# Expert weight pipeline rebuilt around a split-ahead queue, with the final expert's unsplit units, row finalisation and closing arithmetic rescheduled

A Trainium2 kernel in Tile, reviewed for correctness before it was run.

## The reference

~~~python
import jax, jax.numpy as jnp
from jax import lax
import numpy as np
D_MODEL = 1024
BATCH = 1
SEQ = 1024
DEPTH = 1
FOURIER_GROUPS = 4
FOURIER_GROUP_DIM = 128
D_FOURIER = FOURIER_GROUPS * FOURIER_GROUP_DIM
D_CONV = D_MODEL
CONV_WIDTH = 3
N_BRANCHES = 2
D_IN_PROJ = D_FOURIER + 3 * D_CONV + N_BRANCHES * D_MODEL
N_EXPERTS = 16
EC_CAPACITY = 2
D_EXPERT = 2048
N_MOD = 6
RMS_EPS = 1e-6
kernel_name = "hybrid_fourier_shortconv_ecmoe_block"
def rms_norm(x, g):
    xf = x.astype(jnp.float32)
    y = xf * lax.rsqrt(jnp.mean(xf * xf, axis=-1, keepdims=True) + RMS_EPS)
    return (y * g.astype(jnp.float32)).astype(x.dtype)
def modulate(h, shift, scale):
    return h * (1 + scale[:, None, :]) + shift[:, None, :]
def fourier_mix(u):
    b, s, _ = u.shape
    ug = u.reshape(b, s, FOURIER_GROUPS, FOURIER_GROUP_DIM).astype(jnp.float32)
    f = jnp.fft.fftn(ug, axes=(1, 3), norm="ortho")
    return jnp.real(f).reshape(b, s, D_FOURIER).astype(u.dtype)
def centred_conv3(u, w):
    s = u.shape[1]
    up = jnp.pad(u, ((0, 0), (1, 1), (0, 0)))
    return up[:, 0:s] * w[0] + up[:, 1:s + 1] * w[1] + up[:, 2:s + 2] * w[2]
def expert_choice_moe(h, w_router, b_router, w_gate_e, w_up_e, w_down_e):
    b, s, d = h.shape
    cap = EC_CAPACITY * s // N_EXPERTS
    logits = jnp.einsum('bsd,de->bse', h, w_router).astype(jnp.float32) + b_router.astype(jnp.float32)
    probs = jax.nn.softmax(logits, axis=-1)
    vals, idx = lax.top_k(jnp.swapaxes(probs, 1, 2), cap)
    xe = jax.vmap(lambda hb, ib: hb[ib])(h, idx)
    a = jnp.einsum('becd,edf->becf', xe, w_gate_e)
    u = jnp.einsum('becd,edf->becf', xe, w_up_e)
    y = jnp.einsum('becf,efd->becd', jax.nn.silu(a) * u, w_down_e)
    y = y * vals[..., None].astype(y.dtype)
    return jax.vmap(lambda yb, ib: jnp.zeros((s, d), yb.dtype).at[ib.reshape(-1)].add(yb.reshape(-1, d)))(y, idx)
def setup_inputs(seed: int = 0) -> dict:
    key = jax.random.key(seed)
    ks = jax.random.split(key, 20)
    f32 = jnp.float32
    nrm = lambda k, shape, scale: (jax.random.normal(k, shape, f32) * scale).astype(f32)
    D = D_MODEL
    return {
        "x": nrm(ks[0], (BATCH, SEQ, D), 1.0),
        "c": nrm(ks[1], (BATCH, D), 1.0),
        "w_ada": nrm(ks[2], (DEPTH, D, N_MOD * D), 0.5 * D ** -0.5),
        "b_ada": nrm(ks[3], (DEPTH, N_MOD * D), 0.02),
        "g_norm_mix": 1.0 + nrm(ks[4], (DEPTH, D), 0.02),
        "w_in": nrm(ks[5], (DEPTH, D, D_IN_PROJ), D ** -0.5),
        "b_gate": nrm(ks[6], (DEPTH, N_BRANCHES * D), 0.02),
        "w_fourier": nrm(ks[7], (DEPTH, D_FOURIER, D), D_FOURIER ** -0.5),
        "w_conv": nrm(ks[8], (DEPTH, CONV_WIDTH, D_CONV), CONV_WIDTH ** -0.5),
        "w_conv_out": nrm(ks[9], (DEPTH, D_CONV, D), D_CONV ** -0.5),
        "w_o": nrm(ks[10], (DEPTH, D, D), D ** -0.5),
        "g_norm_moe": 1.0 + nrm(ks[11], (DEPTH, D), 0.02),
        "w_router": nrm(ks[12], (DEPTH, D, N_EXPERTS), D ** -0.5),
        "b_router": nrm(ks[13], (DEPTH, N_EXPERTS), 0.01),
        "w_gate_e": nrm(ks[14], (DEPTH, N_EXPERTS, D, D_EXPERT), D ** -0.5),
        "w_up_e": nrm(ks[15], (DEPTH, N_EXPERTS, D, D_EXPERT), D ** -0.5),
        "w_down_e": nrm(ks[16], (DEPTH, N_EXPERTS, D_EXPERT, D), D_EXPERT ** -0.5),
        "g_final": 1.0 + nrm(ks[17], (D,), 0.02),
    }
def reference(x, c, w_ada, b_ada, g_norm_mix, w_in, b_gate, w_fourier, w_conv, w_conv_out, w_o,
              g_norm_moe, w_router, b_router, w_gate_e, w_up_e, w_down_e, g_final):
    D = D_MODEL
    c_act = jax.nn.silu(c)
    for l in range(DEPTH):
        mod = jnp.einsum('bd,dm->bm', c_act, w_ada[l]) + b_ada[l]
        shift_m, scale_m, gate_m, shift_f, scale_f, gate_f = jnp.split(mod, N_MOD, axis=-1)
        h = modulate(rms_norm(x, g_norm_mix[l]), shift_m, scale_m)
        p = jnp.einsum('bsd,dk->bsk', h, w_in[l])
        o1 = D_FOURIER
        o2 = o1 + D_CONV
        o3 = o2 + D_CONV
        o4 = o3 + D_CONV
        u_f = p[..., :o1]
        v, b_g, c_g = p[..., o1:o2], p[..., o2:o3], p[..., o3:o4]
        g_logits = p[..., o4:] + b_gate[l]
        gate_a = jax.nn.sigmoid(g_logits[..., :D])
        gate_b = jax.nn.sigmoid(g_logits[..., D:])
        y_a = jnp.einsum('bsk,kd->bsd', fourier_mix(u_f), w_fourier[l])
        y_b = jnp.einsum('bsk,kd->bsd', b_g * centred_conv3(c_g * v, w_conv[l]), w_conv_out[l])
        z = gate_a * y_a + gate_b * y_b
        mix_out = jnp.einsum('bsd,de->bse', z, w_o[l])
        x = x + gate_m[:, None, :] * mix_out
        h2 = modulate(rms_norm(x, g_norm_moe[l]), shift_f, scale_f)
        moe_out = expert_choice_moe(h2, w_router[l], b_router[l], w_gate_e[l], w_up_e[l], w_down_e[l])
        x = x + gate_f[:, None, :] * moe_out
    return rms_norm(x, g_final)
_drawn_inputs = setup_inputs
def setup_inputs(seed=0):
    import zlib
    import numpy as np
    out = dict(_drawn_inputs(seed))
    spreads = {}
    factors = {'b_ada': 2.846,
     'g_norm_mix': 7.05,
     'b_gate': 8.0,
     'g_norm_moe': 53.294,
     'b_router': 64.0,
     'g_final': 8.56,
     'w_fourier': 3.914}
    for name, (base, spread) in spreads.items():
        noise = np.random.default_rng([zlib.crc32(name.encode()), seed]).standard_normal(out[name].shape)
        drawn = base * np.exp(spread * noise) if base else spread * noise
        out[name] = __import__('jax').numpy.asarray(drawn.astype(out[name].dtype))
    for name, factor in factors.items():
        out[name] = (out[name] * factor).astype(out[name].dtype)
    return out
~~~

## The kernel before

This version passed the check below.

Parts that the change does not touch are left out, as marked.

~~~python
import numpy as np
import concourse.bass as bass
import concourse.tile as tile
from concourse import mybir
F32 = mybir.dt.float32
F32R = mybir.dt.float32r
BF16 = mybir.dt.bfloat16
I32 = mybir.dt.int32
AF = mybir.ActivationFunctionType
OP = mybir.AluOpType
AX = mybir.AxisListType
PSUM = bass.MemoryType.PSUM
P = 128
D = 1024
S = 1024
KD = D // P
ST = S // P
NE = 16
DE = 2048
EPS = 1e-6
CAP = 2 * S // NE
STEPS1 = [(4 * i, 4) for i in range(15)]
NJS = 60
NRA, NRB, NRC, NWO = 7, 4, 1, 6
NWS, NWB = 3, 6
NSH = 0
NCMP = 2
FIN = ((10, 0), (8, 2), (6, 4), (4, 6))
def host_tables():
# ... lines 30 to 48 left out
    f["dfto"] = (np.sin(ang) * nrm)[:, 0:64]
    seg, col, parts = {}, 0, []
    for k, v in f.items():
        seg[k] = (col, col + v.shape[1])
        col += v.shape[1]
        parts.append(np.asarray(v, np.float32))
    s = np.arange(512)[:, None]
    k = np.arange(512)[None, :]
    ang = 2 * np.pi * ((s * k) % 1024) / 1024
    idx = np.zeros((P, 4), np.int64)
    r = np.arange(64)
    for pr in range(2):
        for h in range(2):
            g = 2 * pr + h
            idx[64 * h + r, 2 * pr] = g * 128 + r
            idx[64 * h + r, 2 * pr + 1] = g * 128 + (128 - r) % 128
    js = [np.arange(4) << (30 - 2 * (i + 1)) for i in range(15)]
# ... lines 66 to 69 left out
SEG, TF, TCOS, TSIN, TIDX = host_tables()
class Block:
    def __init__(self, tc, io, out, dbg=None):
# ... lines 73 to 76 left out
        self.dbg = dbg or {}
    def split(self, hi, lo, src):
        a = self.nc.scalar.activation(hi, src, AF.Copy).ins
        self.last = a, self.nc.vector.tensor_tensor(lo, src, hi, op=OP.subtract).ins
        return self.last[1]
    def seg(self, name):
        a, b = SEG[name]
        return self.io["tf"][:, a:b]
    def mm3(self, outs, lhs, rhs, first=True, last=True):
        nc = self.nc
        lh, ll = lhs
# ... lines 88 to 96 left out
    def ramp(self, pool, tmp):
# ... lines 98 to 100 left out
        hf = pool.tile([P, KD, 512], F32, name="hf")
        hg = pool.tile([P, 4, 512], F32, name="hg")
        A = self.cpool.tile([P, KD], F32, name="scale")
        B = self.cpool.tile([P, KD], F32, name="shift")
        def load_x(t):
            x = tmp.tile([P, D], F32, name="x", bufs=4)
            nc.sync.dma_start(out=x, in_=io["x"][0, t * P:(t + 1) * P, :])
            return x
        def norm(x):
            sq = tmp.tile([P, D], BF16, name="sq")
            ss = pool.tile([P, 1], F32, name="ss", bufs=4)
            nc.scalar.activation(sq, x, AF.Square, accum_out=ss)
            rs = self.rstd(pool, ss, "x")
            d = pool.tile([P, P], F32, name="diag", bufs=4)
            nc.vector.tensor_scalar(d, self.ident, rs, None, op0=OP.mult)
            return x, d
        def turn(xs, k):
            ps = self.pss.tile([P, 512], F32, name="sm")
# ... lines 119 to 121 left out
        def load_ada(h):
            ws = []
            for k in range(KD):
                w = self.ld.tile([P, 2, 512], F32, name="ld")
# ... lines 126 to 128 left out
        def ada(h):
            acc = tmp.tile([P, 2, 512], F32, name="acc", bufs=2)
# ... lines 131 to 137 left out
        def modulation(h, acc):
            ps = self.pss.tile([P, 512], F32, name="sm")
# ... lines 140 to 161 left out
        def split_w(i, h, a):
            hi = self.wsp.tile([P, 4, P], F32R, name="wh")
            lo = self.wsp.tile([P, 4, P], F32R, name="wl")
# ... lines 165 to 181 left out
        pn = [[self.pab.tile([P, 512], F32, name=n) for n in ("pa", "pb", "pc")] for _ in range(2)]
# ... lines 183 to 198 left out
        for k in range(4):
            t1 = self.wsum.tile([P, 512], F32, name="s")
# ... lines 201 to 205 left out
        for k in range(4, 8):
            h22 = pool.tile([P, 512], F32, name="h22")
# ... lines 208 to 218 left out
        pn = [self.pab.tile([P, 512], F32, name=n) for n in ("pa", "pb")]
# ... lines 220 to 223 left out
        return hf, hg
    def sums(self, hf, hg):
        nc = self.nc
        b = self.B
# ... lines 228 to 234 left out
    def load_pair(self, i, halves=(0, 1)):
# ... lines 236 to 240 left out
        for h in halves:
            if h not in r:
                r[h] = self.ld.tile([P, 4, 256], F32, name="ld")
                nc.sync.dma_start(out=r[h], in_=self.io["w_in"][0, 512 * h:512 * h + 512, c0:c0 + 256]
                                  .rearrange("(k p) n -> p k n", p=P))
    def split_pair(self, i):
# ... lines 247 to 251 left out
        def sp(x):
            hi = self.wsp.tile([P, 4, P], F32R, name="wh")
            lo = self.wsp.tile([P, 4, P], F32R, name="wl")
            self.split(hi, lo, x)
            return hi, lo
        def tt(x, y, op):
            o = self.wsum.tile([P, 4, P], F32, name="s")
# ... lines 259 to 275 left out
    def project(self, i, c12, c21, c22):
        nc = self.nc
        w = self.split_pair(i)
        B = self.B
        pa = self.pab.tile([P, 512], F32, name="pa")
        pb = self.pab.tile([P, 512], F32, name="pb")
        pc = self.pab.tile([P, 512], F32, name="pc")
        p1 = self.p15.tile([P, 512], F32, name="p1")
        p5 = self.p15.tile([P, 512], F32, name="p5")
# ... lines 285 to 301 left out
    def fold_u(self, g, p0, p1):
        nc = self.nc
        u1 = self.p15.tile([P, 512], F32, name=("p1", "p5")[g % 2])
        nc.scalar.activation(u1, p1, AF.Copy)
        eo = self.ld.tile([P, D], F32, name="ld")
# ... lines 307 to 312 left out
    def ada_rest(self, pool, q):
        nc = self.nc
        io = self.io
        acc = pool.tile([P, D], F32, name="acc")
# ... lines 317 to 319 left out
        for k in range(KD):
            w = self.ld.tile([P, D], F32, name="ld")
# ... lines 322 to 325 left out
        row = pool.tile([1, D], F32, name="acc")
        for i in range(2):
            ps = self.pss.tile([P, 512], F32, name="sm")
# ... lines 329 to 332 left out
    def conv(self, pool, n, i):
# ... lines 334 to 336 left out
        v = pool.tile([P, 2, S], F32, name="q", bufs=2)
        pa = pair(i, v)
        nc.scalar.activation(v[:, 0, 0:512], pa, AF.Copy)
        cv = pool.tile([P, 2, S + 2], F32, name="cv")
# ... lines 341 to 346 left out
        t = pool.tile([P, 2, S], F32, name="q", bufs=2)
# ... lines 348 to 354 left out
        b = pool.tile([P, 2, S], F32, name="q", bufs=2)
# ... lines 356 to 360 left out
    def gate(self, pool, n, i):
        nc = self.nc
        t = pool.tile([P, 2, S], F32, name="q", bufs=2)
# ... lines 364 to 368 left out
    def fourier(self, pool, tmp):
# ... lines 370 to 372 left out
        rf = tmp.tile([P, b - a], F32, name="rf")
        nc.gpsimd.dma_start(out=rf, in_=io["tf"][:, a:b])
        rr = tmp.tile([P, b - a], F32R, name="rr")
        nc.vector.tensor_copy(rr, rf)
        r = {n: rr[:, SEG[n][0] - a:SEG[n][1] - a] for n in ("alts", "one2", "altk")}
        idx = tmp.tile([P, 4], I32, name="fidx")
        nc.gpsimd.dma_start(out=idx, in_=io["ti"][:, 0:4])
        nmask = tmp.tile([P, 1], F32, name="nmask")
# ... lines 381 to 383 left out
        def load_table(n):
            raws[n] = []
            for i in range(2):
                raw = self.ld.tile([P, 2, 512], F32, name="ld")
                nc.sync.dma_start(out=raw, in_=io[n][256 * i:256 * i + 256, :].rearrange("(k p) n -> p k n", p=P))
                raws[n].append(raw)
        for g in range(4):
            eo = self.ld.tile([P, D], F32, name="ld")
# ... lines 392 to 394 left out
        vl = tmp.tile([P, 4, 96], F32, name="vl")
        rl = tmp.tile([1, 96], F32, name="rl")
# ... lines 397 to 399 left out
        def table(n):
            hi = pool.tile([P, 4, 512], F32R, name=n + "hi")
            lo = pool.tile([P, 4, 512], F32R, name=n + "lo")
# ... lines 403 to 407 left out
        def channel(g):
            pr, h = g // 2, g % 2
            if h == 0:
                vs[pr] = ([tmp.tile([P, 4, P], F32R, name="ve" + x, bufs=2) for x in "hl"],
                          [tmp.tile([P, 4, P], F32R, name="vo" + x, bufs=2) for x in "hl"],
                          [tmp.tile([1, P], F32R, name="row" + x, bufs=2) for x in "hl"])
# ... lines 414 to 416 left out
            eo = self.psm.tile([P, 2, 4, P], F32, name="mm")
# ... lines 418 to 423 left out
            rw = self.pss.tile([P, 512], F32, name="sm")
# ... lines 425 to 431 left out
        def posq(pr):
            vo = vs[pr][1]
            q = self.psm.tile([P, S], F32, name="mm")[:, 0:512]
# ... lines 435 to 437 left out
            qh = pool.tile([P, 512], F32R, name=f"q{pr}h")
            ql = pool.tile([P, 512], F32R, name=f"q{pr}l")
# ... lines 440 to 454 left out
        vlr = [tmp.tile([P, 4, 96], F32R, name="vl" + x) for x in "hl"]
        rlr = [tmp.tile([1, 96], F32R, name="rl" + x) for x in "hl"]
# ... lines 457 to 463 left out
        wp = [pool.tile([P, 2, D], F32R, name="cos" + x) for x in ("hi", "lo")]
        wm = [pool.tile([P, 2, D], F32R, name="sin" + x) for x in ("hi", "lo")]
        for pr in range(2):
            fb = []
            for i in range(2):
                x = self.ld.tile([P, D], F32, name="ld")
# ... lines 470 to 473 left out
            w = self.ld.tile([P, D], F32, name="ld")
# ... lines 475 to 478 left out
        wl = self.ld.tile([P, D], F32, name="ld")[0:96, :]
# ... lines 480 to 483 left out
        wls = pool.tile([96, D], F32R, name="wls")
# ... lines 485 to 487 left out
    def load_cv(self, k):
        t = self.ld.tile([P, S], F32, name="ld")
        self.nc.sync.dma_start(out=t, in_=self.cv_d[k * P:(k + 1) * P, :])
        self.split(self.chi[:, k, :], self.clo[:, k, :], t)
    def load_wc(self, j):
# ... lines 493 to 495 left out
        raw = self.ld.tile([P, KD, P], F32, name="ld")
        nc.sync.dma_start(out=raw, in_=self.io["w_conv_out"][0, :, j * P:(j + 1) * P].rearrange("(k p) n -> p k n", p=P))
        hi = self.wsp.tile([P, KD, P], F32R, name="whi")
        lo = self.wsp.tile([P, KD, P], F32R, name="wlo")
        self.split(hi, lo, raw)
        self.wc[j] = (hi, lo)
    def merge(self, j):
# ... lines 503 to 507 left out
        ps = self.psm.tile([P, S], F32, name="mm")
# ... lines 509 to 513 left out
        sb = self.ld.tile([P, S], F32, name="ld")
        nc.sync.dma_start(out=sb, in_=self.sg_d[D + j * P:D + (j + 1) * P, :])
        sa = self.ld.tile([P, S], F32, name="ld")
        nc.sync.dma_start(out=sa, in_=self.sg_d[js, :])
        nc.vector.tensor_tensor(sb, ps, sb, op=OP.mult)
        pq = self.psm.tile([P, 1024], F32, name="mm")
        ny = self.pss.tile([P, 512], F32, name="sm")
# ... lines 521 to 534 left out
    def merge_out(self, pool, j, js, pq, ny, sa, sb):
        nc = self.nc
        qs = pool.tile([P, 512], F32, name="qs")
        nc.scalar.activation(qs, pq[:, 512:1024], AF.Copy)
        ya = pool.tile([P, S], F32, name="ya")
# ... lines 540 to 546 left out
    def load_wo(self, pool, k):
        raw = pool.tile([P, D], F32, name="ld")
# ... lines 549 to 551 left out
    def consts(self, pool, tmp):
        nc = self.nc
        self.ident = pool.tile([P, P], F32, name="ident")
        nc.scalar.dma_start(out=self.ident, in_=self.seg("ident"))
        self.vrow = tmp.tile([72, P], F32, name="vrow")
        io = self.io
        r = 0
        for name, n in (("c", 8), ("b_ada", 16), ("b_gate", 16), ("w_conv", 24), ("g_norm_mix", 8)):
            src = io[name]
            if name == "b_ada":
                src = src[:, 0:2048]
            if name == "w_conv":
                src = src[0].rearrange("w (a b) -> (w a) b", b=P)
            else:
                src = src.rearrange("o (a b) -> (o a) b", b=P)
            nc.scalar.dma_start(out=self.vrow[r:r + n, :], in_=src)
            r += n
        ps = self.pss.tile([P, 512], F32, name="sm")
        nc.tensor.transpose(ps[:, 0:72], self.vrow, self.ident[0:72, 0:72])
        self.col = pool.tile([P, 72], F32, name="col")
        nc.vector.tensor_copy(self.col, ps[:, 0:72])
        self.cact = pool.tile([P, 8], F32, name="cact")
        nc.scalar.activation(self.cact, self.col[:, 0:8], AF.Silu)
        self.bada, self.bgate, self.wconv, self.gmix = (
            self.col[:, 8:24], self.col[:, 24:40], self.col[:, 40:64], self.col[:, 64:72])
        for n in ("ones", "neghalf", "dfte", "dfto"):
            a, b = SEG[n]
            t = pool.tile([P, b - a], F32, name=n)
            nc.scalar.dma_start(out=t, in_=self.seg(n))
            setattr(self, n, t)
    def warm(self, psum, n):
        t = psum()
        with self.tc.issue_after(self.pe):
            for _ in range(n):
                self.nc.tensor.matmul(t[:, 0:P], lhsT=self.ident, rhs=self.ident, start=True, stop=True)
    def rstd(self, pool, ss, name):
        nc = self.nc
        n = ss.shape[1]
        ms = pool.tile([P, n], F32, name=name + "ms")
        nc.vector.tensor_scalar(ms, ss, 1.0 / D, EPS, op0=OP.mult, op1=OP.add)
        rs = pool.tile([P, n], F32, name=name + "rs", bufs=2)
        nc.gpsimd.tensor_tensor(rs, ms, self.neghalf[:, 0:n], op=OP.pow)
        return rs
    def posdft(self, pool, v, row, cos, r, m, nm):
        nc = self.nc
        mm = self.psm.tile([P, S], F32, name="mm")
        ps, p5 = mm[:, 0:512], mm[:, 512:1024]
        vh, vl = v
        for st in range(4):
            self.mm3([ps[0:m, :]], (vh[:, st, :], vl[:, st, :]), [(cos[0][:, st, :], cos[1][:, st, :])],
                     first=(st == 0), last=False)
        for i, x in enumerate(row):
            nc.tensor.matmul(ps[0:m, :], lhsT=x, rhs=r["altk"][0:1, :], start=False, stop=(i == 1))
        n = 0
        for st in range(4):
            for x in v:
                nc.tensor.matmul(p5[0:m, 0:2], lhsT=x[:, st, :], rhs=r["alts"], start=(n == 0), stop=False)
                n += 1
        for i, x in enumerate(row):
            nc.tensor.matmul(p5[0:m, 0:2], lhsT=x, rhs=r["one2"][0:1, :], start=False, stop=(i == 1))
        if nm == "l":
            st = pool.tile([96, 514], F32R, name="lst")
            nc.scalar.activation(st[:, 0:512], ps[0:m, :], AF.Copy)
            nc.scalar.activation(st[:, 512:514], p5[0:m, 0:2], AF.Copy)
            nc.vector.tensor_tensor(st[32:64, 0:512], ps[32:64, :], st[32:64, 0:512], op=OP.subtract)
            nc.vector.tensor_tensor(st[32:64, 512:514], p5[32:64, 0:2], st[32:64, 512:514], op=OP.subtract)
            return st
        hi = pool.tile([P, 514], F32R, name=nm + "h")
        lo = pool.tile([P, 514], F32R, name=nm + "l")
        self.split(hi[:, 0:512], lo[:, 0:512], ps)
        self.split(hi[:, 512:514], lo[:, 512:514], p5[:, 0:2])
        return hi, lo
    def mix_start(self, pool, wpool, woraw, ya, last):
        nc = self.nc
        io = self.io
        def load_z(t, k1=KD):
            ts = slice(t * P, (t + 1) * P)
            zr = self.ld.tile([P, KD, P], F32, name="ld")
            nc.sync.dma_start(out=zr[:, 0:k1, :], in_=self.z_d[0:k1 * P, ts].rearrange("(k p) s -> p k s", p=P))
            return zr
        def split_z(zr, k1=KD):
            z = [pool.tile([P, KD, P], F32R, name="z" + x, bufs=2) for x in "hl"]
# ... lines 634 to 637 left out
        self.wo = [wpool.tile([P, KD, D], F32R, name="wo" + x) for x in "hl"]
# ... lines 639 to 651 left out
    def mix_out(self, pool):
        nc = self.nc
        io = self.io
        split_z, load_z, zs = self.mixo
        def turn(x2, xt, hf):
            xth, xtl, pt = xt
            hs = slice(4 * hf, 4 * hf + 4)
# ... lines 659 to 661 left out
        def turned():
            return (pool.tile([P, KD, P], F32R, name="hth"), pool.tile([P, KD, P], F32R, name="htl"),
                    self.psm.tile([P, KD, P], F32, name="mm"))
        def logits(pl, xt, hf):
            for k in range(4 * hf, 4 * hf + 4):
                nc.tensor.matmul(pl[:, 0:2 * NE], lhsT=xt[0][:, k, :], rhs=wr[:, k, :], start=(k == 0), stop=False,
# ... lines 668 to 670 left out
        def softmax(t, rs, pl):
            lg = pool.tile([P, NE], F32, name="lg", bufs=2)
            nc.vector.scalar_tensor_tensor(lg, in0=pl[:, 0:NE], scalar=rs, in1=rb, op0=OP.mult, op1=OP.add)
            nc.vector.scalar_tensor_tensor(lg, in0=pl[:, NE:2 * NE], scalar=rs, in1=lg, op0=OP.mult, op1=OP.add)
            mn = pool.tile([P, 1], F32, name="mx", bufs=2)
            nc.vector.tensor_reduce(mn, lg, axis=AX.X, op=OP.min)
            se = pool.tile([P, 1], F32, name="se", bufs=2)
# ... lines 678 to 680 left out
        def load_router():
            vr = pool.tile([24, P], F32, name="vr")
            nc.sync.dma_start(out=vr[0:16, :], in_=self.mod_d[:, 1024:3072].rearrange("o (a b) -> (o a) b", b=P))
            nc.sync.dma_start(out=vr[16:24, :], in_=io["g_norm_moe"].rearrange("o (a b) -> (o a) b", b=P))
            wrf = pool.tile([P, KD, NE], F32, name="wrf")
            nc.sync.dma_start(out=wrf, in_=io["w_router"][0].rearrange("(k p) e -> p k e", p=P))
            rb = pool.tile([P, NE], F32, name="rb")
            nc.sync.dma_start(out=rb, in_=io["b_router"].partition_broadcast(P))
            vc = pool.tile([P, 24], F32, name="vc")
            wsf = pool.tile([P, KD, NE], F32, name="wsf")
            wr = pool.tile([P, KD, 2 * NE], F32R, name="wr")
            yield wr, rb
            pv = self.pss.tile([P, 512], F32, name="sm")
# ... lines 694 to 702 left out
            pv = self.pss.tile([P, 512], F32, name="sm")
# ... lines 704 to 706 left out
        def psum():
            return self.pss.tile([P, 512], F32, name="sm")
        def add_x(x2, ps, i):
            cs = slice(512 * i, 512 * i + 512)
            nc.vector.tensor_tensor(x2[:, cs], ps[:, cs], x2[:, cs], op=OP.add)
        def sumsq(x2, h2, ss, i):
            cs = slice(512 * i, 512 * i + 512)
            nc.scalar.activation(h2[:, cs], x2[:, cs], AF.Square, accum_out=ss[:, i:i + 1])
        def factor(ss):
            nc.vector.tensor_tensor(ss[:, 0:1], ss[:, 0:1], ss[:, 1:2], op=OP.add)
            return self.rstd(pool, ss[:, 0:1], "y")
        def scaled(x2, h2, i):
            cs = slice(512 * i, 512 * i + 512)
            nc.vector.tensor_tensor(h2[:, cs], x2[:, cs], a2[:, cs], op=OP.mult)
        def norm(x2, h2, rs, ts, eng):
            for i in range(2):
                cs = slice(512 * i, 512 * i + 512)
# ... lines 724 to 746 left out
        for t in range(ST):
            ts = slice(t * P, (t + 1) * P)
            zh, zl = zs.pop(0)
            x2 = self.ld.tile([P, D], F32, name="ld")
            nc.sync.dma_start(out=x2, in_=io["x"][0, ts, :])
            if t == 0:
                sf = pool.tile([P, D], F32, name="sf")
                nc.sync.dma_start(out=sf, in_=self.mod_d[0:1, 1024:2048].partition_broadcast(P))
                a2 = pool.tile([P, D], F32, name="a2")
                nc.sync.dma_start(out=a2, in_=self.mod_d[0:1, 2048:3072].partition_broadcast(P))
                gn = pool.tile([P, D], F32, name="h2")
# ... lines 758 to 763 left out
            ps = self.psm.tile([P, D], F32, name="mm")
            h2 = pool.tile([P, D], F32, name="h2")
            ss = pool.tile([P, 2], F32, name="ss2", bufs=2)
# ... lines 767 to 805 left out
            def spare():
                return self.psm.tile([P, D], F32, name="mm")
# ... lines 808 to 818 left out
    def router_consts(self, pool):
        nc = self.nc
        self.js = pool.tile([P, NJS], I32, name="js")
        nc.sync.dma_start(out=self.js, in_=self.io["ti"][:, 4:4 + NJS])
        self.pos = pool.tile([P, ST, NE], F32, name="pos")
        self.v5 = pool.tile([P, ST, NE, 5], BF16, name="v5")
        tk = self.tok.rearrange("p (t a) -> p t a", a=2)
        nc.vector.tensor_copy(self.v5[:, :, :, 0:2], tk[:, :, None, :].to_broadcast([P, ST, NE, 2]))
        self.prow = pool.tile([P, NCMP, (ST - 1) * P], F32, name="prow")
        self.place = pool.tile([P, NCMP, ST], F32, name="place")
# ... lines 829 to 831 left out
    def compare(self, t, es, psum):
# ... lines 833 to 838 left out
        cnt = pool.tile([P, 3, ne], F32, name=f"cnt{ne}", bufs=2)
# ... lines 840 to 848 left out
        for i, e in enumerate(es):
            w = n if last else n + P
            m = pool.tile([P, (ST - 1) * P], BF16, name="cmp", bufs=2)
# ... lines 852 to 854 left out
        for i, e in enumerate(es):
            own = pool.tile([P, P], BF16, name="own", bufs=2)
# ... lines 857 to 859 left out
            if last:
                own = pool.tile([P, P], BF16, name="own", bufs=2)
# ... lines 862 to 874 left out
    def weights3(self, pool, e0, e1):
        nc = self.nc
        res = self.prob[:, :, e0:e1]
        for i in range(3):
            dst = self.v5[:, :, e0:e1, 2 + i]
            nc.vector.tensor_copy(dst, res)
            if i < 2:
                nres = pool.tile([P, ST, e1 - e0], F32, name=f"res{i}_{e0}")
                nc.vector.tensor_tensor(nres, res, dst, op=OP.subtract)
                res = nres
    def router(self, pool, e0, e1, steps):
# ... lines 886 to 889 left out
        base = pool.tile([P, ne, 1], F32, name="base" + tg)
        nc.vector.memset(base, 0.0)
        for col, J in steps:
            cand = pool.tile([P, ne, J], I32, name="cand" + tg)
# ... lines 894 to 896 left out
            mask = pool.tile([P, ST, ne, J], BF16, name="mask" + tg)
# ... lines 898 to 900 left out
            ps = self.ptp.tile([P, 512], F32, name="tp")
# ... lines 902 to 905 left out
            ok = pool.tile([P, ne, J], F32, name="ok" + tg)
            nc.vector.scalar_tensor_tensor(ok, in0=ps[:, 0:J * ne].rearrange("p (e j) -> p e j", j=J),
                                           scalar=CAP - 0.5, in1=cf, op0=OP.is_ge, op1=OP.mult)
            base = pool.tile([P, ne, 1], F32, name="base2" + tg)
            nc.vector.tensor_reduce(base, ok, axis=AX.X, op=OP.max)
        ge = pool.tile([P, ST, 2, ne], BF16, name="ge" + tg)
# ... lines 912 to 916 left out
        for d in (1, 2, 4):
            nx = pool.tile([P, ST, 2 * ne], BF16, name=f"ec{d}" + tg)
# ... lines 919 to 922 left out
        ps = self.ptp.tile([P, 512], F32, name="tp")
# ... lines 924 to 927 left out
        pn = self.ptp.tile([P, 512], F32, name="tp")
# ... lines 929 to 931 left out
        ng = pool.tile([P, 1, ne], F32, name="ng" + tg)
        nc.vector.tensor_scalar(ng[:, 0, :], pn[:, 0:ne], -999.0, None, op0=OP.add)
        pos = self.pos[:, :, e0:e1]
        po2 = pool.tile([P, ST, ne], F32, name="po2" + tg)
# ... lines 936 to 948 left out
    def pick(self, pool, e):
        nc = self.nc
        oh = pool.tile([P, ST, P], BF16, name="oh")
# ... lines 952 to 954 left out
        ps = self.ptp.tile([P, 512], F32, name="tp")
        r5 = pool.tile([P, 5], F32, name="r5", bufs=2)
        def take(a, b):
            for t in range(ST):
                self.pe = nc.tensor.matmul(ps[:, a:b], lhsT=oh[:, t, :], rhs=self.v5[:, t, e, a:b], start=(t == 0),
# ... lines 960 to 962 left out
        if not e:
            self.warm(lambda: self.pau.tile([P, 512], F32, name="u"), 22)
        idx = pool.tile([P, 1], I32, name="idx", bufs=3)
        self.after = nc.vector.scalar_tensor_tensor(idx, in0=r5[:, 0:1], scalar=float(P), in1=r5[:, 1:2], op0=OP.mult,
                                                    op1=OP.add).ins
        val = pool.tile([P, 1], F32, name="val", bufs=3)
        xg = pool.tile([P, D], F32, name="xg")
# ... lines 970 to 977 left out
    def turn(self, pool, idx, val, xg):
        nc = self.nc
        xh = pool.tile([P, KD, P], F32R, name="xh")
        xl = pool.tile([P, KD, P], F32R, name="xl")
        for hf in range(2):
            pt = self.ptp.tile([P, 4, P], F32, name="tp")
            for k in range(4):
                nc.tensor.transpose(pt[:, k, :], xg[:, (4 * hf + k) * P:(4 * hf + k + 1) * P], self.ident)
            self.turned = self.split(xh[:, 4 * hf:4 * hf + 4, :], xl[:, 4 * hf:4 * hf + 4, :], pt)
        return idx, val, xh, xl
    def fetch(self, eng=None):
        eng = eng or self.nc.sync
        i = self.nfetch
        if i >= len(self.ulist):
            return
        name, e, r0, r1, c0, c1 = self.ulist[i]
        p = self.ring[i % len(self.ring)]
        raw = p.tile([P, 2048], F32, name="raw")
        assert name or self.scattered
        k = (r1 - r0) // P
        src = self.io[name][0, e] if name else self.x2_d
        eng.dma_start(out=raw.rearrange("p (k n) -> p k n", k=k),
                      in_=src[r0:r1, c0:c1].rearrange("(k p) n -> p k n", p=P))
        self.units.append((None if name else r0 // P, raw))
        self.nfetch += 1
    def take(self):
        row, raw = self.units.pop(0)
        while row is not None:
            self.rows.append(self.final(row, raw))
            row, raw = self.units.pop(0)
        return raw
    def step(self):
        for r in self.rows:
            with self.tc.issue_after(self.pin[0]), self.tc.issue_after(self.pin[1]):
                next(r, None)
    def plain(self, rows):
        raw = self.take().rearrange("p (i k n) -> p i k n", i=2, k=rows // 2)
        for i in range(2):
            yield raw[:, i]
            if i:
                self.fetch()
            self.step()
    def unit(self, rows):
        raw = self.take()
        nc = self.nc
        for i in range(2):
            hi = self.wsp.tile([P, 1024], F32R, name="whi")
            lo = self.wsp.tile([P, 1024], F32R, name="wlo")
            src = raw[:, 1024 * i:1024 * i + 1024]
            if self.npop < NWS:
                nc.scalar.activation(hi, src, AF.Copy)
                with self.tc.issue_after(self.after):
                    nc.vector.tensor_tensor(lo, src, hi, op=OP.subtract)
            elif self.npop < NWB:
                with self.tc.issue_after(self.hold):
                    self.split(hi, lo, src)
            else:
                self.split(hi, lo, src)
            self.npop += 1
            if i:
                if self.npop <= NWS:
                    with self.tc.issue_after(self.gather):
                        self.fetch(nc.gpsimd)
                else:
                    self.fetch()
            self.pin = self.last
            self.step()
            yield hi.rearrange("p (k n) -> p k n", k=rows // 2), lo.rearrange("p (k n) -> p k n", k=rows // 2)
    def expert(self, pool, e, picked, side):
        nc = self.nc
        idx, val, xh, xl = picked
        last = e == NE - 1
        hs = {}
        ht = {}
        y = self.py.tile([P, D], F32, name="y")
        def up(fc, name):
            ps = self.pau.tile([P, 512], F32, name=name)
            k = 0
            for b in range(2):
                for j, (wh, wl) in enumerate(self.unit(4)):
                    if self.npop > NWB and (j == 0 or self.ranked < 2):
                        with self.tc.issue_after(self.hold):
                            next(side, None)
                    for i in range(2):
                        self.mm3x(ps, (xh[:, k, :], xl[:, k, :]), (wh[:, i, :], wl[:, i, :]), k == 0, k == KD - 1)
                        k += 1
                if self.left:
                    self.left.pop()()
            return ps
        def put(fc):
            pt = self.ptp.tile([P, 4, P], F32, name="tp")
            h = hs.pop(fc)
            for i in range(4):
                nc.tensor.transpose(pt[:, i, :], h[:, i * P:(i + 1) * P], self.ident)
            hf = None
            if last and fc in (1, 2):
                hf = pool.tile([P, 4, P], F32, name="htf")
                nc.scalar.activation(hf, pt, AF.Copy)
                if fc == 2:
                    ht[fc] = (None, None, hf)
                    return
            hh = pool.tile([P, 4, P], F32R, name="hth", bufs=2)
            hl = pool.tile([P, 4, P], F32R, name="htl", bufs=2)
            self.split(hh, hl, pt)
            ht[fc] = (hh, hl, hf)
        def down(fc, b):
            if last and (fc, b) in ((1, 1), (2, 0), (2, 1)):
                for i, w in enumerate(self.plain(2)):
                    for n in (0, 512):
                        nc.tensor.matmul(y[:, n:n + 512], lhsT=ht[fc][2][:, 2 * b + i, :], rhs=w[:, 0, n:n + 512],
                                         start=False, stop=False)
                return
            for i, (wh, wl) in enumerate(self.unit(2)):
                if i == 0:
                    next(side, None)
                f = 4 * fc + 2 * b + i
                self.mm3([y[:, 0:512], y[:, 512:1024]], [t[:, 2 * b + i, :] for t in ht[fc][0:2]],
                         [(wh[:, 0, n:n + 512], wl[:, 0, n:n + 512]) for n in (0, 512)],
                         first=(f == 0), last=(f == 15))
        for fc in range(4):
            pa = up(fc, "a")
            if last and fc == 0:
                self.gl = pool.tile([P, D], F32, name="ys")
                nc.gpsimd.dma_start(out=self.gl, in_=self.io["g_final"].rearrange("(o d) -> o d", o=1)
                                    .partition_broadcast(P))
            if fc:
                put(fc - 1)
            pu = up(fc, "u")
            h = pool.tile([P, 512], F32, name="h", bufs=2)
            nc.scalar.activation(h, pa, AF.Silu)
            nc.vector.tensor_tensor(h, pu, h, op=OP.mult)
            hs[fc] = h
            if fc == 1:
                if last:
                    xg = pool.tile([P, D], F32, name="xg")
                    nc.gpsimd.indirect_dma_start(out=xg, out_offset=None, in_=self.x2_d,
                                                 in_offset=bass.IndirectOffsetOnAxis(ap=idx[:, 0:1], axis=0))
                else:
                    while self.ranked < e + 2:
                        next(side, None)
                    with self.tc.issue_after(self.after):
                        nxt = self.pick(pool, e + 1)
            if fc:
                down(fc - 1, 0)
                if fc == 3:
                    put(3)
                down(fc - 1, 1)
        down(3, 0)
        if not last:
            nxt = self.turn(pool, *nxt)
        if not last:
            down(3, 1)
            def add():
                ys = pool.tile([P, D], F32, name="ys")
                nc.vector.scalar_tensor_tensor(ys, in0=y, scalar=val, in1=self.gf, op0=OP.mult, op1=OP.mult)
                nc.gpsimd.indirect_dma_start(out=self.x2_d,
                                             out_offset=bass.IndirectOffsetOnAxis(ap=idx[:, 0:1], axis=0),
                                             in_=ys, in_offset=None, compute_op=OP.add)
                self.scattered = e == NE - 2
            self.left.append(add)
            return nxt
        w = list(self.unit(2))
        for _ in range(8):
            self.step()
        ss = pool.tile([P, 3], F32, name="sse")
        for n, cs in enumerate((slice(0, 512), slice(512, 768), slice(768, 1024))):
            for i, (wh, wl) in enumerate(w):
                self.mm3x(y[:, cs], [t[:, 2 + i, :] for t in ht[3][0:2]], (wh[:, 0, cs], wl[:, 0, cs]), False, i == 1,
                          skip_group_check=n == 2)
            h = pool.tile([P, 512], F32, name="h", bufs=2)[:, 0:cs.stop - cs.start]
            nc.vector.scalar_tensor_tensor(h, in0=y[:, cs], scalar=val, in1=self.gf[:, cs], op0=OP.mult, op1=OP.mult)
            nc.vector.tensor_tensor(xg[:, cs], xg[:, cs], h, op=OP.add)
            nc.scalar.activation(h, xg[:, cs], AF.Square, accum_out=ss[:, n:n + 1])
            nc.vector.tensor_tensor(xg[:, cs], xg[:, cs], self.gl[:, cs], op=OP.mult)
        st = pool.tile([P, 1], F32, name="sst")
        nc.vector.tensor_reduce(st, ss, axis=AX.X, op=OP.add)
        rs = self.rstd(pool, st, "e")
        nc.vector.tensor_scalar(xg[:, 0:512], xg[:, 0:512], rs, None, op0=OP.mult)
        nc.scalar.activation(xg[:, 512:1024], xg[:, 512:1024], AF.Copy, scale=rs)
        nc.gpsimd.indirect_dma_start(out=self.out[0], out_offset=bass.IndirectOffsetOnAxis(ap=idx[:, 0:1], axis=0),
                                     in_=xg, in_offset=None)
    def mm3x(self, o, lhs, rhs, first, last, **kw):
        nc = self.nc
        nc.tensor.matmul(o, lhsT=lhs[0], rhs=rhs[0], start=first, stop=False, **kw)
        nc.tensor.matmul(o, lhsT=lhs[1], rhs=rhs[0], start=False, stop=False, **kw)
        nc.tensor.matmul(o, lhsT=lhs[0], rhs=rhs[1], start=False, stop=last, **kw)
    def final(self, t, x):
        nc = self.nc
        pool = self.mp
        x = x.rearrange("p (a d) -> p a d", a=2)
        ss = pool.tile([P, 2], F32, name="ss3", bufs=2)
        for a in range(2):
            sq = pool.tile([P, D], BF16, name="oh")
            nc.scalar.activation(sq, x[:, a, :], AF.Square, accum_out=ss[:, a:a + 1])
            yield
        rs = self.rstd(pool, ss, "f")
        yield
        for a in range(2):
            nc.vector.scalar_tensor_tensor(x[:, a, :], in0=x[:, a, :], scalar=rs[:, a:a + 1], in1=self.gl,
                                           op0=OP.mult, op1=OP.mult)
            if a:
                nc.sync.dma_start(out=self.out[0, t * P:(t + 2) * P, :].rearrange("(a p) d -> p a d", p=P), in_=x)
            yield
    def run(self):
        tc, nc = self.tc, self.nc
# ... lines 1183 to 1186 left out
        self.mod_d = tc.dram_tile([1, 4096], F32, name="mod_d")
        self.x2_d = tc.dram_tile([S, D], F32, name="x2_d")
        self.h2_d = tc.dram_tile([S, D], F32, name="h2_d")
        def pool(name, side="left", bufs=1, **kw):
            g = tc.tile_pool(name=name, bufs=bufs, side=side, reuse_waits="tile", **kw)
# ... lines 1192 to 1196 left out
        self.prob = self.cpool.tile([P, ST, NE], F32, name="prob")
        self.u512 = self.cpool.tile([P, 4], F32, name="u512")
# ... lines 1199 to 1202 left out
        self.B = {n: [bset.tile([P, 4, 512], F32R, name=n + x) for x in "hl"]
# ... lines 1204 to 1218 left out
        for n in ("t2", "t3"):
            self.B[n] = [bset2.tile([P, 4, 512], F32R, name=n + x) for x in "hl"]
# ... lines 1221 to 1237 left out
        self.chi = cv.tile([P, KD, S], F32R, name="chi")
        self.clo = cv.tile([P, KD, S], F32R, name="clo")
# ... lines 1240 to 1248 left out
        for j in range(KD):
            mg = self.merge(j)
            if j == 5:
                self.gm = m.tile([P, D], F32, name="gm")
# ... lines 1253 to 1259 left out
        self.ulist = []
        for e in range(NE):
            dn = [("w_down_e", e, 256 * b, 256 * b + 256, 0, D) for b in range(8)]
            for f in range(4):
# ... lines 1264 to 1267 left out
            self.ulist += dn[6:8]
        for i, t in FIN:
            self.ulist.insert(len(self.ulist) - i, (None, NE - 1, P * t, P * t + 256, 0, D))
        self.nfetch, self.npop, self.units, self.rows = 0, 0, [], []
        def last():
            return self.merge_out(m, KD - 1, *mg)
# ... lines 1274 to 1276 left out
        self.onesb = p.tile([P, P], BF16, name="onesb")
        nc.vector.memset(self.onesb, 1.0)
        self.trib = p.tile([P, P], BF16, name="trib")
        nc.gpsimd.dma_start(out=self.trib, in_=self.seg("tri"))
        for n in ("slot", "tok", "upper"):
            a, b = SEG[n]
            t = p.tile([P, b - a], F32, name=n)
# ... lines 1284 to 1286 left out
        self.cmpp = p
        graw, raw = pool("rawa", bufs=NRA)
        self.mix_out(mo)
        self.ring = [raw] * NRA
        for _ in range(NRA):
            self.fetch()
        close(gmo, gwo, gld, gpss, gpsm)
        gptp, self.ptp = pool("ptp", bufs=2, space=PSUM)
        gpau, self.pau = pool("pau", bufs=2, space=PSUM)
        gpy, self.py = pool("py", space=PSUM)
        gwsp, self.wsp = pool("mwsp", "right", bufs=NWB)
        grawb, rawb = pool("rawb", "right", bufs=NRB)
        grawc, rawc = pool("rawc", "right", bufs=NRC)
        self.ring = [raw] * NRA + [rawb] * NRB + [rawc] * NRC
        gmp, mp = pool("moe")
        self.mp = mp
        self.gf = mp.tile([P, D], F32, name="gf")
        nc.sync.dma_start(out=self.gf, in_=self.mod_d[0:1, 3072:4096].partition_broadcast(P))
        def psum():
            return self.ptp.tile([P, 512], F32, name="tp")
        cmp = self.compare(ST - 1, (0,), psum)
        next(cmp)
        self.warm(lambda: self.pau.tile([P, 512], F32, name="a"), 5)
        for _ in cmp:
            pass
        self.warm(lambda: self.pau.tile([P, 512], F32, name="a"), 8)
        with tc.issue_after(self.after):
            picked = self.pick(mp, 0)
        self.hold = self.after
        self.ranked = 1
        self.psum = psum
        with tc.issue_after(self.gather):
            for _ in range(NRB + NRC):
                self.fetch(nc.gpsimd)
        side = self.route_rest(mp)
        picked = self.turn(mp, *picked)
        self.hold = self.turned
        self.left = []
        for e in range(NE):
            picked = self.expert(mp, e, picked, side)
        close(grawc, grawb, gwsp, gmp, graw, gc, gpy, gpau, gptp, gconst)
_INS = ["x", "c", "w_ada", "b_ada", "g_norm_mix", "w_in", "b_gate", "w_fourier", "w_conv", "w_conv_out", "w_o",
        "g_norm_moe", "w_router", "b_router", "w_gate_e", "w_up_e", "w_down_e", "g_final"]
_TABLES = {"tf": TF, "cos": TCOS, "sin": TSIN, "ti": TIDX}
def kernel(**inputs):
    import concourse.bacc as bacc
    from concourse.bass_utils import run_bass_kernel_spmd
    nc = bacc.Bacc("TRN2", target_bir_lowering=False, num_devices=1)
    arrays, io = {}, {}
    for name in _INS + list(_TABLES):
        a = np.ascontiguousarray(inputs[name] if name in inputs else _TABLES[name])
        arrays[f"in_{name}_dram"] = a
        io[name] = nc.dram_tensor(f"in_{name}_dram", a.shape, mybir.dt.from_np(a.dtype), kind="ExternalInput").ap()
    out = nc.dram_tensor("out_0_dram", (1, S, D), F32, kind="ExternalOutput").ap()
    with tile.TileContext(nc) as tc:
        Block(tc, io, out).run()
    r = run_bass_kernel_spmd(nc, [arrays], core_ids=[0])
    return r.results[0]["out_0_dram"]
~~~

## The change

The change separates preparing expert weights from using them. `half()` splits or passes through the next half unit and keeps up to `NWB` halves queued across unit and expert boundaries, so ScalarE and VectorE run ahead of TensorE. A precomputed `plan` marks the few units of the last expert that are multiplied unsplit, and `free()` refills the raw ring in unit order once a unit has been read. The scatter-add is issued at the end of its expert, Silu runs as soon as its matmul is done, row finalisation is moved later in the unit list, and the order of the last expert's closing VectorE work is pinned.

~~~diff
--- before.py
+++ after.py
@@ -24,9 +24,11 @@
 NRA, NRB, NRC, NWO = 7, 4, 1, 6
 NWS, NWB = 3, 6
 NSH = 0
 NCMP = 2
-FIN = ((10, 0), (8, 2), (6, 4), (4, 6))
+PICK = 1
+FIN = ((8, 0), (7, 2), (5, 4), (4, 6))
+PLAIN = ((1, 1), (2, 0), (2, 1))
 def host_tables():
     f = {}
     p = np.arange(P)
     f["ident"] = np.eye(P)
@@ -583,16 +585,16 @@
         t = psum()
         with self.tc.issue_after(self.pe):
             for _ in range(n):
                 self.nc.tensor.matmul(t[:, 0:P], lhsT=self.ident, rhs=self.ident, start=True, stop=True)
-    def rstd(self, pool, ss, name):
+    def rstd(self, pool, ss, name, tell=False):
         nc = self.nc
         n = ss.shape[1]
         ms = pool.tile([P, n], F32, name=name + "ms")
-        nc.vector.tensor_scalar(ms, ss, 1.0 / D, EPS, op0=OP.mult, op1=OP.add)
+        i = nc.vector.tensor_scalar(ms, ss, 1.0 / D, EPS, op0=OP.mult, op1=OP.add).ins
         rs = pool.tile([P, n], F32, name=name + "rs", bufs=2)
         nc.gpsimd.tensor_tensor(rs, ms, self.neghalf[:, 0:n], op=OP.pow)
-        return rs
+        return (rs, i) if tell else rs
     def posdft(self, pool, v, row, cos, r, m, nm):
         nc = self.nc
         mm = self.psm.tile([P, S], F32, name="mm")
         ps, p5 = mm[:, 0:512], mm[:, 512:1024]
@@ -1009,22 +1011,21 @@
     def step(self):
         for r in self.rows:
             with self.tc.issue_after(self.pin[0]), self.tc.issue_after(self.pin[1]):
                 next(r, None)
-    def plain(self, rows):
-        raw = self.take().rearrange("p (i k n) -> p i k n", i=2, k=rows // 2)
-        for i in range(2):
-            yield raw[:, i]
-            if i:
-                self.fetch()
-            self.step()
-    def unit(self, rows):
-        raw = self.take()
-        nc = self.nc
-        for i in range(2):
+    def half(self):
+        nc = self.nc
+        rows, plain = self.plan[self.nunit]
+        i = self.nhalf
+        if i == 0:
+            self.raw = self.take()
+        src = self.raw[:, 1024 * i:1024 * i + 1024]
+        if plain:
+            parts = [src]
+        else:
             hi = self.wsp.tile([P, 1024], F32R, name="whi")
             lo = self.wsp.tile([P, 1024], F32R, name="wlo")
-            src = raw[:, 1024 * i:1024 * i + 1024]
+            parts = [hi, lo]
             if self.npop < NWS:
                 nc.scalar.activation(hi, src, AF.Copy)
                 with self.tc.issue_after(self.after):
                     nc.vector.tensor_tensor(lo, src, hi, op=OP.subtract)
@@ -1032,18 +1033,32 @@
                 with self.tc.issue_after(self.hold):
                     self.split(hi, lo, src)
             else:
                 self.split(hi, lo, src)
+                self.pin = self.last
             self.npop += 1
-            if i:
-                if self.npop <= NWS:
-                    with self.tc.issue_after(self.gather):
-                        self.fetch(nc.gpsimd)
-                else:
-                    self.fetch()
-            self.pin = self.last
-            self.step()
-            yield hi.rearrange("p (k n) -> p k n", k=rows // 2), lo.rearrange("p (k n) -> p k n", k=rows // 2)
+        self.queue.append([x.rearrange("p (k n) -> p k n", k=rows // 2) for x in parts])
+        if i:
+            if not plain:
+                self.free(self.nunit)
+            self.nunit += 1
+        self.nhalf = 1 - i
+        self.step()
+    def free(self, n):
+        self.read.add(n)
+        while self.nfree in self.read:
+            self.nfree += 1
+            if self.nfree == 1:
+                with self.tc.issue_after(self.gather):
+                    self.fetch(self.nc.gpsimd)
+            else:
+                self.fetch()
+    def unit(self):
+        for i in range(2):
+            while len(self.queue) < NWB and self.nunit < len(self.plan):
+                self.half()
+            self.nused += 1
+            yield self.queue.pop(0)
     def expert(self, pool, e, picked, side):
         nc = self.nc
         idx, val, xh, xl = picked
         last = e == NE - 1
@@ -1053,26 +1068,24 @@
         def up(fc, name):
             ps = self.pau.tile([P, 512], F32, name=name)
             k = 0
             for b in range(2):
-                for j, (wh, wl) in enumerate(self.unit(4)):
-                    if self.npop > NWB and (j == 0 or self.ranked < 2):
+                for j, (wh, wl) in enumerate(self.unit()):
+                    if self.nused > NWB and (j == 0 or self.ranked < 2):
                         with self.tc.issue_after(self.hold):
                             next(side, None)
                     for i in range(2):
                         self.mm3x(ps, (xh[:, k, :], xl[:, k, :]), (wh[:, i, :], wl[:, i, :]), k == 0, k == KD - 1)
                         k += 1
-                if self.left:
-                    self.left.pop()()
             return ps
         def put(fc):
             pt = self.ptp.tile([P, 4, P], F32, name="tp")
             h = hs.pop(fc)
             for i in range(4):
                 nc.tensor.transpose(pt[:, i, :], h[:, i * P:(i + 1) * P], self.ident)
             hf = None
             if last and fc in (1, 2):
-                hf = pool.tile([P, 4, P], F32, name="htf")
+                hf = pool.tile([P, 4, P], F32, name="htf", bufs=2)
                 nc.scalar.activation(hf, pt, AF.Copy)
                 if fc == 2:
                     ht[fc] = (None, None, hf)
                     return
@@ -1080,35 +1093,36 @@
             hl = pool.tile([P, 4, P], F32R, name="htl", bufs=2)
             self.split(hh, hl, pt)
             ht[fc] = (hh, hl, hf)
         def down(fc, b):
-            if last and (fc, b) in ((1, 1), (2, 0), (2, 1)):
-                for i, w in enumerate(self.plain(2)):
+            if last and (fc, b) in PLAIN:
+                for i, (w,) in enumerate(self.unit()):
                     for n in (0, 512):
                         nc.tensor.matmul(y[:, n:n + 512], lhsT=ht[fc][2][:, 2 * b + i, :], rhs=w[:, 0, n:n + 512],
                                          start=False, stop=False)
+                self.free(24 * e + (24 - 2 * (4 - fc) + b if fc == 3 else 6 * fc + 8 + b))
                 return
-            for i, (wh, wl) in enumerate(self.unit(2)):
+            for i, (wh, wl) in enumerate(self.unit()):
                 if i == 0:
                     next(side, None)
                 f = 4 * fc + 2 * b + i
                 self.mm3([y[:, 0:512], y[:, 512:1024]], [t[:, 2 * b + i, :] for t in ht[fc][0:2]],
                          [(wh[:, 0, n:n + 512], wl[:, 0, n:n + 512]) for n in (0, 512)],
                          first=(f == 0), last=(f == 15))
         for fc in range(4):
             pa = up(fc, "a")
+            h = pool.tile([P, 512], F32, name="h", bufs=2)
+            nc.scalar.activation(h, pa, AF.Silu)
             if last and fc == 0:
                 self.gl = pool.tile([P, D], F32, name="ys")
                 nc.gpsimd.dma_start(out=self.gl, in_=self.io["g_final"].rearrange("(o d) -> o d", o=1)
                                     .partition_broadcast(P))
             if fc:
                 put(fc - 1)
             pu = up(fc, "u")
-            h = pool.tile([P, 512], F32, name="h", bufs=2)
-            nc.scalar.activation(h, pa, AF.Silu)
             nc.vector.tensor_tensor(h, pu, h, op=OP.mult)
             hs[fc] = h
-            if fc == 1:
+            if fc == PICK:
                 if last:
                     xg = pool.tile([P, D], F32, name="xg")
                     nc.gpsimd.indirect_dma_start(out=xg, out_offset=None, in_=self.x2_d,
                                                  in_offset=bass.IndirectOffsetOnAxis(ap=idx[:, 0:1], axis=0))
@@ -1126,33 +1140,37 @@
         if not last:
             nxt = self.turn(pool, *nxt)
         if not last:
             down(3, 1)
-            def add():
-                ys = pool.tile([P, D], F32, name="ys")
-                nc.vector.scalar_tensor_tensor(ys, in0=y, scalar=val, in1=self.gf, op0=OP.mult, op1=OP.mult)
-                nc.gpsimd.indirect_dma_start(out=self.x2_d,
-                                             out_offset=bass.IndirectOffsetOnAxis(ap=idx[:, 0:1], axis=0),
-                                             in_=ys, in_offset=None, compute_op=OP.add)
-                self.scattered = e == NE - 2
-            self.left.append(add)
+            ys = pool.tile([P, D], F32, name="ys")
+            nc.vector.scalar_tensor_tensor(ys, in0=y, scalar=val, in1=self.gf, op0=OP.mult, op1=OP.mult)
+            nc.gpsimd.indirect_dma_start(out=self.x2_d, out_offset=bass.IndirectOffsetOnAxis(ap=idx[:, 0:1], axis=0),
+                                         in_=ys, in_offset=None, compute_op=OP.add)
+            self.scattered = e == NE - 2
             return nxt
-        w = list(self.unit(2))
+        w = list(self.unit())
         for _ in range(8):
             self.step()
         ss = pool.tile([P, 3], F32, name="sse")
+        tc, order = self.tc, self.pin[1]
         for n, cs in enumerate((slice(0, 512), slice(512, 768), slice(768, 1024))):
             for i, (wh, wl) in enumerate(w):
                 self.mm3x(y[:, cs], [t[:, 2 + i, :] for t in ht[3][0:2]], (wh[:, 0, cs], wl[:, 0, cs]), False, i == 1,
                           skip_group_check=n == 2)
             h = pool.tile([P, 512], F32, name="h", bufs=2)[:, 0:cs.stop - cs.start]
-            nc.vector.scalar_tensor_tensor(h, in0=y[:, cs], scalar=val, in1=self.gf[:, cs], op0=OP.mult, op1=OP.mult)
-            nc.vector.tensor_tensor(xg[:, cs], xg[:, cs], h, op=OP.add)
+            with tc.issue_after(order):
+                nc.vector.scalar_tensor_tensor(h, in0=y[:, cs], scalar=val, in1=self.gf[:, cs], op0=OP.mult,
+                                               op1=OP.mult)
+            order = nc.vector.tensor_tensor(xg[:, cs], xg[:, cs], h, op=OP.add).ins
             nc.scalar.activation(h, xg[:, cs], AF.Square, accum_out=ss[:, n:n + 1])
-            nc.vector.tensor_tensor(xg[:, cs], xg[:, cs], self.gl[:, cs], op=OP.mult)
+            if n < 2:
+                with tc.issue_after(order):
+                    order = nc.vector.tensor_tensor(xg[:, cs], xg[:, cs], self.gl[:, cs], op=OP.mult).ins
         st = pool.tile([P, 1], F32, name="sst")
         nc.vector.tensor_reduce(st, ss, axis=AX.X, op=OP.add)
-        rs = self.rstd(pool, st, "e")
+        rs, order = self.rstd(pool, st, "e", True)
+        with tc.issue_after(order):
+            nc.vector.tensor_tensor(xg[:, cs], xg[:, cs], self.gl[:, cs], op=OP.mult)
         nc.vector.tensor_scalar(xg[:, 0:512], xg[:, 0:512], rs, None, op0=OP.mult)
         nc.scalar.activation(xg[:, 512:1024], xg[:, 512:1024], AF.Copy, scale=rs)
         nc.gpsimd.indirect_dma_start(out=self.out[0], out_offset=bass.IndirectOffsetOnAxis(ap=idx[:, 0:1], axis=0),
                                      in_=xg, in_offset=None)
@@ -1268,8 +1286,14 @@
             self.ulist += dn[6:8]
         for i, t in FIN:
             self.ulist.insert(len(self.ulist) - i, (None, NE - 1, P * t, P * t + 256, 0, D))
         self.nfetch, self.npop, self.units, self.rows = 0, 0, [], []
+        self.plan = []
+        for e in range(NE):
+            for f in range(5):
+                self.plan += [(4, False)] * (4 if f < 4 else 0)
+                self.plan += [(2, e == NE - 1 and (f - 1, b) in PLAIN) for b in range(2 if f else 0)]
+        self.nunit, self.nhalf, self.nfree, self.nused, self.queue, self.read = 0, 0, 0, 0, [], set()
         def last():
             return self.merge_out(m, KD - 1, *mg)
         self.mix_start(mo, wo, woraw, ya, last)
         close(gor, gm)
@@ -1320,9 +1344,8 @@
                 self.fetch(nc.gpsimd)
         side = self.route_rest(mp)
         picked = self.turn(mp, *picked)
         self.hold = self.turned
-        self.left = []
         for e in range(NE):
             picked = self.expert(mp, e, picked, side)
         close(grawc, grawb, gwsp, gmp, graw, gc, gpy, gpau, gptp, gconst)
 _INS = ["x", "c", "w_ada", "b_ada", "g_norm_mix", "w_in", "b_gate", "w_fourier", "w_conv", "w_conv_out", "w_o",
~~~

## The check

The check is the build for the chip, then a run in the instruction-level simulator with its race detector on. The run must end, and the outputs must be finite and agree with the reference within bounds. The ways it can end:

A. it passes
B. a data race: two accesses to the same memory (SBUF, PSUM or DRAM) that nothing orders, a PSUM bank conflict among them
C. a semaphore race: a wait that different increments can meet, or an increment or clear that is not ordered with a wait and can change what the wait sees
D. deadlock or hang: instructions wait on each other for ever, whether the build finds the cycle, the simulator stops, or the run times out
E. NaN or inf turns up in an output or on the way
F. wrong values: finite, but they differ from the reference by more than the check allows
G. a read of memory that was never written or still holds another tile's data, or an access out of bounds
H. the build refuses the kernel: no space, an operand or instruction that the hardware rules do not allow, or a check of the builder such as low-precision accumulation
I. the chip stops the program with an error

## The review, before the run

**Plan against unit list.** Each expert has 4 up units, three groups of 4 up plus 2 down, then 2 down, which is 24. `self.plan` yields the same sequence, 384 in all. For expert 15, `PLAIN` falls on local units 15, 20 and 21. The `free` expression `6 * fc + 8 + b` gives 15 for (1,1), 20 for (2,0) and 21 for (2,1). One-element queue entries therefore meet only `for i, (w,)`, and pairs meet only `(wh, wl)`. Safe.

**Split slots (`whi`, `wlo`, 6 buffers each).** `unit()` fills the queue to six and pops one, and it emits another half only when it is resumed. By then the popped half's matmuls have been traced. Half h reuses the slot of half h-6 or older, whose readers are already emitted. Plain halves take no slot. `w = list(self.unit())` pops the last two halves with nothing left to split. Safe.

**Raw ring (12 slots).** Fetch 12+n is issued when unit n is freed, and it reuses list position n. With the new `FIN`, row units sit at positions 376, 378, 381 and 383. The largest fetch index is 387, which reuses position 375, so no row slot is reused. Position 375 is the plain unit (1,1). Its `free(375)` follows its matmuls, so the refill waits for real readers.

**Starvation of `self.units`.** While unit 375 is unread, `nfree` stays at 375 and 387 of 388 entries are fetched. The queue reaches at most half 756 in that time, which is unit 378 at position 380. `free(375)` then also releases 376 and 377 and issues the last fetch. `units.pop(0)` never meets an empty list.

**`assert name or self.scattered`.** Row fetch 376 is issued when unit 364 is freed, as half 729 is split before half 724 is yielded. That is expert 15's third unit. Expert 14's scatter is now traced at the end of expert 14, so the flag is true and the `x2_d` read follows the write in tracked order.

**Row generators.** Rows join at halves 752, 754, 758 and 760 and need five steps each. `ss3` is live for steps 1–3 and `frs` for steps 3–5. The third row's `ss3` reuses the first's after half 754. The third `frs` (half 760) reuses the first's, last read at half 756. The fourth is likewise clear. All rows end by half 764, before the eight extra steps. `self.pin` is set by every ordinary split from the seventh onward, long before a row exists.

**Start-up.** Six halves are traced before the first matmul, with the old `after` and `hold` edges. The `nfree == 1` branch picks the same single gpsimd refill as the old `npop <= NWS` test. `nused` replaces `npop` in the side-work gate with an equal value at each yield.

**Tiles in the expert.** `h` has two buffers. The early Silu for fc reuses the slot of fc-2, whose transposes ran in the previous fc. Silu reads bank "a" while the "u" matmuls write another bank. `ys` becomes `gl` only after the last scatter has read it. `y` is read by the scatter's VectorE step before the next expert writes it.

**Closing arithmetic.** Every `issue_after` edge points to an earlier VectorE instruction, so no cycle appears. The third `h` waits for the first Square. The last `gl` multiply comes after `ms` and before both `rs` scalings. PE's third slice shares a bank with the second slice's read, and Tile serialises that, as before. Products and sums are the same, so the numerics hold.

**Least trust.** `htf` goes to `bufs=2`, adding 2 KiB per partition. Raw rings take 96 KiB and split tiles 48 KiB. The moe pool's large tiles come to about 38 KiB, and router and constants to perhaps 23 KiB. That is near 205 KiB of the roughly 208 usable that the Trainium skill's SBUF page states. It appears to fit, but hidden tiles leave the margin uncertain.

Chances: A 79, B 3, C 1, D 5, E 1, F 2, G 1, H 7, I 1.

Forecast: A

## The result

The version passed the check. It also gave the right result on a Trainium2 chip.

## Why

The result is a pass in the simulator and a right result on the chip. No earlier try and no run with a part left out is shown, so the reasons below come from counting through the printed code. Every "would have" below is not run.

**Split tiles.** `while len(self.queue) < NWB` caps the queue at six, and `whi` and `wlo` have `bufs=NWB`, also six. When half h is emitted, at most five halves are queued and h-6, where there is one, has been popped. Its matmuls are already in the code, because `unit()` resumes only after the caller's loop body. A cap of seven would have made a split wait for matmuls that come after it in the code. `w = list(self.unit())` pops two halves with no matmul between, but `self.nunit < len(self.plan)` is false by then, so nothing new is split.

**Raw ring.** Twelve fetches are made before the loop, and freeing unit n issues fetch 12+n. With 384 weight units and four row entries there are 388 entries, so the last, 387, needs unit 375 freed. That unit is plain and read directly by TensorE, so `half()` skips its `free`. `down` calls `free` after the matmuls, with 24·15 + 6·1 + 8 + 1 = 375.

Until then `nfree` stays at 375 and entries 0 to 386 are fetched. The furthest half taken is 756, in unit 378 at position 380, so `self.units.pop(0)` finds data. A wrong index there would have left `nfree` stuck at 375, and taking unit 383 at position 387 would have popped an empty list during the build.

**Row reads of `x2_d`.** The first row entry is at position 376, and its fetch comes with unit 364. That happens when half 729 is emitted, before half 724 is yielded, well inside expert 15. Expert 14's scatter and `self.scattered = e == NE - 2` now stand at the end of expert 14. The read therefore follows the write in code order, and Tile has both accesses to order.

The old arrangement would not have survived the look-ahead. With the row at position 374 and the scatter deferred through `self.left`, the fetch would have come with half 725, before half 720 was yielded and so before the deferred scatter. `assert name or self.scattered` would have stopped the build. Either change alone, the earlier scatter or the later position, clears that assertion by this count.

**Early Silu.** `h` is now written before `put(fc - 1)` reads the previous `h`. Its `bufs=2` makes that legal: the slot reused belongs to fc-2, whose transposes stand in the previous trip. With one buffer the Silu would have needed a slot whose reader comes later in the code.

**Row generators.** They start at halves 752, 754, 758 and 760 and take five steps. `ss3` and `frs` have two buffers each, and the third row's tiles are written after the first row's last reads. All four output writes are in the code before the last expert's scatter into `out`.

**Closing arithmetic.** `if n < 2` drops the third `gl` product from the loop, and the line after `rstd` restores it, relying on `cs` still being `slice(768, 1024)`. Without that line the last 256 columns of those rows would have lacked `g_final`. Its Square precedes it in the code and feeds `st`, so the norm still uses unscaled values.

**Not settled.** The build shows that SBUF suffices but not by how much. No run shows which of the `issue_after` edges matter, or whether `htf` needs its second buffer. By the code `htf` looks like a matter of overlap only, since `down(1, 1)` stands before `put(2)`. Where lines are left out, the order inside `pick` and `route_rest` is taken on the strength of the pass.

## On a chip

On a chip each accumulating scatter into `x2_d` must have fully landed before the next scatter or the row reads, an order in which the race detector, which covers DRAM, reported no gap: the Trainium skill's page "DMA: Bandwidth & Descriptors" says an accumulate reads its destination and writes later, with nothing held between, and that only the full completion count means the data has landed. Here the chip run also gave the right result, which agrees with the order Tile drew from the code but does not measure its margin.

## The review in hindsight

The forecast was right. The deciding step was the starvation count: "The queue reaches at most half 756 in that time, which is unit 378 at position 380." Together with the check that `6 * fc + 8 + b` gives 15, it closed the one place where look-ahead, deferred frees and inserted row entries could have run the list dry. The count of fetch 376 against half 729 closed the `self.scattered` assertion in the same way.

One claim was too broad: "`nused` replaces `npop` in the side-work gate with an equal value at each yield." The old `npop` did not count plain halves, while `nused` does, so the two differ by two in expert 15's last four up units. Both are far above `NWB` there, so the gate `self.nused > NWB` is unaffected.

The SBUF sum was an estimate over partly hidden tiles and was rightly named the least trusted place; only the build closed it.

## What to carry to other kernels

When preparation is made to run ahead of use, recount three things with real indices: the queue limit against the slots of the prepared tiles, the furthest entry taken against the entries fetched while the oldest free is outstanding, and every flag or assertion whose setter used to come earlier in the code than the reader. A buffer consumed directly can be refilled only once the consuming instructions have read it, while one that is copied or split can be refilled once every instruction of the copy or split that reads it has finished; Tile adds that wait, and without Tile the kernel has to order the refill itself. When a statement is moved out of a loop, check the loop variable it still uses and the later line that restores its effect.
